# A change to a kernel

A Trainium2 kernel in raw Bass. Each change is traced through the code before it is run; then its result is given, and at the end why.

## The inputs

From the reference program:

~~~python
D_MODEL = 1024
BATCH = 1
SEQ = 256
DEPTH = 2
CHUNK = 64
N_A_LAYERS = DEPTH // 2
N_B_LAYERS = DEPTH - N_A_LAYERS
N_DENSE_LAYERS = (DEPTH + 1) // 2
N_MOE_LAYERS = DEPTH // 2
A_HEADS = 8
A_HEAD_DIM = D_MODEL // A_HEADS
A_WIDTH = A_HEADS * A_HEAD_DIM
A_CONV = 4
A_IN_COLS = 4 * A_WIDTH + 2 * A_HEADS
B_Q_HEADS = 16
B_KV_HEADS = 4
B_HEAD_DIM = 64
B_GROUP = B_Q_HEADS // B_KV_HEADS
WINDOW = 128
WINDOW_CHUNKS = WINDOW // CHUNK
BAND = (WINDOW_CHUNKS + 1) * CHUNK
REL_BUCKETS = 32
REL_MAX_DIST = 128
D_FF = 2816
N_EXPERTS = 8
TOP_K = 2
D_FF_EXPERT = 3584
MOE_BLOCK = 256
EPS = 1e-6
kernel_name = "hybrid_yoco_deltanet_swa_sink_moe"
_drawn_inputs = setup_inputs
def setup_inputs(seed: int = 0) -> dict:
    key = jax.random.key(seed)
    ks = iter(jax.random.split(key, 32))
    f32 = jnp.float32
    def nrm(shape, scale):
        return jax.random.normal(next(ks), shape, f32) * scale
    def gain(shape):
        return 1.0 + nrm(shape, 0.02)
    dt = jnp.exp(jax.random.uniform(next(ks), (N_A_LAYERS, A_HEADS), f32,
                                    math.log(1e-3), math.log(1e-1)))
    return {
        "x": nrm((BATCH, SEQ, D_MODEL), 1.0),
        "attn_norm_w": gain((DEPTH, D_MODEL)),
        "ffn_norm_w": gain((DEPTH, D_MODEL)),
        "a_w_in": nrm((N_A_LAYERS, D_MODEL, A_IN_COLS), D_MODEL ** -0.5),
        "a_conv_w": nrm((N_A_LAYERS, A_CONV, 3 * A_WIDTH), A_CONV ** -0.5),
        "a_a_log": jnp.log(jax.random.uniform(next(ks), (N_A_LAYERS, A_HEADS), f32, 1.0, 16.0)),
        "a_dt_bias": dt + jnp.log(-jnp.expm1(-dt)),
        "a_onorm_w": gain((N_A_LAYERS, A_HEAD_DIM)),
        "a_w_out": nrm((N_A_LAYERS, A_WIDTH, D_MODEL), A_WIDTH ** -0.5),
        "kv_norm_w": gain((D_MODEL,)),
        "w_kv": nrm((D_MODEL, 2 * B_KV_HEADS * B_HEAD_DIM), D_MODEL ** -0.5),
        "b_w_q": nrm((N_B_LAYERS, D_MODEL, B_Q_HEADS * B_HEAD_DIM), D_MODEL ** -0.5),
        "b_sinks": nrm((N_B_LAYERS, B_Q_HEADS), 0.5),
        "b_w_o": nrm((N_B_LAYERS, B_Q_HEADS * B_HEAD_DIM, D_MODEL), (B_Q_HEADS * B_HEAD_DIM) ** -0.5),
        "rel_bias": nrm((REL_BUCKETS, B_Q_HEADS), 0.5),
        "ffn_w_gate": nrm((N_DENSE_LAYERS, D_MODEL, D_FF), D_MODEL ** -0.5),
        "ffn_w_up": nrm((N_DENSE_LAYERS, D_MODEL, D_FF), D_MODEL ** -0.5),
        "ffn_w_down": nrm((N_DENSE_LAYERS, D_FF, D_MODEL), D_FF ** -0.5),
        "moe_router": nrm((N_MOE_LAYERS, D_MODEL, N_EXPERTS), D_MODEL ** -0.5),
        "moe_w_gate": nrm((N_MOE_LAYERS, N_EXPERTS, D_MODEL, D_FF_EXPERT), D_MODEL ** -0.5),
        "moe_w_up": nrm((N_MOE_LAYERS, N_EXPERTS, D_MODEL, D_FF_EXPERT), D_MODEL ** -0.5),
        "moe_w_down": nrm((N_MOE_LAYERS, N_EXPERTS, D_FF_EXPERT, D_MODEL), D_FF_EXPERT ** -0.5),
        "final_norm_w": gain((D_MODEL,)),
    }
def setup_inputs(seed=0):
    import zlib
    import numpy as np
    out = dict(_drawn_inputs(seed))
    spreads = {}
    factors = {'kv_norm_w': 4.477, 'b_sinks': 40.213, 'final_norm_w': 7.971}
    for name, (base, spread) in spreads.items():
        noise = np.random.default_rng([zlib.crc32(name.encode()), seed]).standard_normal(out[name].shape)
        drawn = base * np.exp(spread * noise) if base else spread * noise
        out[name] = __import__('jax').numpy.asarray(drawn.astype(out[name].dtype))
    for name, factor in factors.items():
        out[name] = (out[name] * factor).astype(out[name].dtype)
    return out
~~~

## The kernel

This version passes the check below. Parts that the changes do not touch are left out, as marked.

~~~python
import math
from contextlib import ExitStack
import numpy as np
import concourse.bass as bass
from concourse import mybir
F32 = mybir.dt.float32
F32R = mybir.dt.float32r
I32 = mybir.dt.int32
U32 = mybir.dt.uint32
ALU = mybir.AluOpType
ACT = mybir.ActivationFunctionType
AX = mybir.AxisListType
P = 128
T, D = 256, 1024
NT, KT = T // P, D // P
# ... lines 16 to 18 left out
JP = H // 2
# ... lines 20 to 26 left out
FF, FS = 2816, 256
E, TOPK = 8, 2
FE, ES = 3584, 512
NF, NE = FF // FS, FE // ES
# ... lines 31 to 85 left out
        self.eng, self.sem, self.base, self.n = eng, sem, 0, 0
# ... lines 87 to 96 left out
def trunk(nc, ins, consts, cat, out):
    ctx = ExitStack()
    with ctx:
        def sb(name, shape, dt=F32):
            return ctx.enter_context(nc.sbuf_tensor(name, shape, dt))
        def sem(name):
            return ctx.enter_context(nc.semaphore(name))
# ... lines 104 to 107 left out
        h = sb("h", [P, NT, D])
# ... lines 109 to 112 left out
        xn_space = sb("xn_space", [P, NT * D + 16])
        xn = nc.alloc_sbuf_tensor_at("xn", [P, NT, D], F32, offset=xn0)
        rows = [sb(f"norm_row{k}", [P, D]) for k in range(2)]
# ... lines 116 to 122 left out
        ws0 = -(-nc.sbuf_base // 64) * 64
        ws = nc.alloc_sbuf_tensor_at("ws", [P, 28672], F32, offset=ws0)
        def rounded(name, words, at):
            return nc.alloc_sbuf_tensor_at(name, [P, words], F32R, offset=at)
        whi = [rounded(f"weights_hi{k}", 4096, ws0 + 4 * o_) for k, o_ in enumerate((20480, 16384, 8192))]
        wlo = [rounded(f"weights_lo{k}", 4096, ws0 + 4 * o_) for k, o_ in enumerate((24576, 12288, 4096))]
        first_chunk = nc.alloc_sbuf_tensor_at("first_chunk", [P, KT * ES], F32, offset=ws0 + 4 * 24576)
        qhi = [rounded(f"qkv_hi{k}", 4096, ws0 + 4 * o_) for k, o_ in enumerate((11776, 16896))]
        qlo = [rounded(f"qkv_lo{k}", 4096, slot0 + 4 * k * KT * 512) for k in range(3)]
        x0h = rounded("qkv_x_hi", KT * T, ws0 + 4 * 24064)
        x0l = rounded("qkv_x_lo", KT * T, xn0)
        last_hi = rounded("last_down_hi", 2048, ws0 + 4 * 18432)
        last_lo = rounded("last_down_lo", 2048, ws0 + 4 * 10240)
        last_hTh = rounded("last_hidden_hi", 512, ws0 + 4 * 14336)
        last_hTl = rounded("last_hidden_lo", 512, ws0 + 4 * 22528)
        hTh = rounded("hidden_hi", 512, ws0 + 4 * 1024)
        hTl = rounded("hidden_lo", 512, ws0 + 4 * 1536)
        end_hTh = rounded("end_hidden_hi", 512, xn0 + 4 * D)
# ... lines 141 to 146 stand in the diff
        xn_rows = nc.dram_tensor("xn_rows", (T + P, D), F32, kind="Internal").ap()
        h_rows = nc.dram_tensor("h_rows", (T + P, D), F32, kind="Internal").ap()
        bias_rows = nc.dram_tensor("bias_rows", (QH, RELS + 1), F32, kind="Internal")
        def K(name):
            o, n = cat[name]
# ... lines 152 to 162 left out
        def rstd_of(k):
            return k if k < 3 else k - 1
# ... lines 165 to 168 left out
        g8 = [view(s, 0, KT, 512) for s in slot]
        d4 = [view(s, 0, 4, D) for s in slot]
# ... lines 171 to 197 left out
        gT = xn[:, :, :].rearrange("p t (h c) -> p (t h) c", c=T)
# ... lines 199 to 211 left out
        PT = view(ws, 2304, T)
        ye = view(ws, 2560, D)
        sel = view(ws, 3584, NT, E)
        slot_rhs = view(ws, 3600, NT, 2)
        xg_e = xn[:, 0, :]
        ss = view(sm, 352, 5, NT, 2)
        rs = view(sm, 12, 6, NT)
# ... lines 219 to 256 left out
        wi = view(sm, 640, NT, ITEMS + 2)
        posc = view(sm, 690, NT)
        wcur = view(sm, 692, NT)
        half = view(sm, 694, 2)
        den2 = view(sm, 696, NT, 1)
# ... lines 262 to 268 stand in the diff
        s_xta, s_xtv = sem("s_xta"), sem("s_xtv")
        s_xth, s_xtl = sem("s_xth"), sem("s_xtl")
        q_hi, q_lo, q_lop, s_x0h, s_x0l = (sem(n) for n in ("q_hi", "q_lo", "q_lop", "s_x0h", "s_x0l"))
        s_h = sem("s_h")
        w_hi = [sem(f"w_hi{k}") for k in range(3)]
# ... lines 274 to 303 left out
        m_P, m_gath, m_X, m_Pt, m_PT = (sem(n) for n in ("m_P", "m_gath", "m_X", "m_Pt", "m_PT"))
        m_Xl = sem("m_Xl")
        s_rows, m_slot, m_next, m_now = (sem(n) for n in ("s_rows", "m_slot", "m_next", "m_now"))
        s_hback = sem("s_hback")
        m_rows, m_added, m_turn, m_free = (sem(n) for n in ("m_rows", "m_added", "m_turn", "m_free"))
        m_g, m_u, m_t, m_d = (sem(n) for n in ("m_g", "m_u", "m_t", "m_d"))
# ... lines 310 to 316 stand in the diff
        w_in, conv_w = ins["a_w_in"], ins["a_conv_w"]
        NATIVE = {0: 0, 2: 1, 4: 2}
        first_gate = view(slot[1], KT * FS, KT, FS)
        class Mlp:
            def __init__(self, g, u, t, d, act, hid, hT, hTl, first, cols):
                self.g, self.u, self.t, self.d, self.act, self.hid, self.hT, self.hTl = g, u, t, d, act, hid, hT, hTl
                self.first, self.cols = first, cols
        ffn = Mlp(f_g, f_u, f_t, f_d, f_act, f_hid, f_hT, f_hTl, 0, KT * FS)
# ... lines 325 to 330 stand in the diff
        block = ctx.enter_context(nc.Block())
        def cols(w, c0, n):
            return w[:, c0:c0 + n].rearrange("(k p) n -> p k n", p=P)
        @block.sync
        def _(sp):
            sp.dma_start(h[:, :, :], ins["x"][0].rearrange("(t p) d -> p t d", p=P)).then_inc(s_x, 16)
            def load(k, dst, src, free=None, count=0):
                if free is not None:
                    sp.wait_ge(free, count)
                sp.dma_start(dst, src).then_inc(loaded[k], 16)
            sp.wait_ge(s_const, 16)
# ... lines 342 to 348 stand in the diff
                elif c < 9:
                    load(c % 3, g8[c % 3], cols(w, c0, 512), s_proj, 4 * (c - 3) + 4)
                else:
                    load(c % 3, g8[c % 3], cols(w, c0, 512), s_gate_mm, 2)
            wg, wu, wd = ins["ffn_w_gate"][0], ins["ffn_w_up"][0], ins["ffn_w_down"][0]
            gf = [view(s, 0, KT, FS) for s in slot]
            df = view(slot[2], 0, 2, D)
            def ffn_gu(k, w, s, free, count):
                load(k, gf[k], w[:, bass.ds(s * FS, FS)].rearrange("(k p) n -> p k n", p=P), free, count)
# ... lines 358 to 364 stand in the diff
            with sp.Fori(2, NF) as s:
                ffn_gu(0, wg, s, w_lo[0], 2 * s)
                ffn_gu(1, wu, s, w_lo[1], 2 * s)
                ffn_d(s - 1, w_lo[2], 2 * s - 2)
            ffn_d(NF - 1, w_lo[2], 2 * NF - 2)
            load(0, g8[0], cols(ins["w_kv"], 0, 512), w_lo[0], 2 * NF)
            load(1, g8[1], cols(ins["b_w_q"][0], 0, 512), w_lo[1], 2 * NF)
            load(2, g8[2], cols(ins["b_w_q"][0], 512, 512), w_lo[2], 2 * NF)
            mg, mu, md = ins["moe_w_gate"][0], ins["moe_w_up"][0], ins["moe_w_down"][0]
            sp.wait_ge(f_g, NF)
            sp.dma_start(view(first_chunk, 0, KT, ES), cols(mg[0], 0, ES)).then_inc(s_first, 16)
            load(0, g8[0], cols(ins["b_w_o"][0], 0, 512), s_vmm2, 2)
            load(1, g8[1], cols(ins["b_w_o"][0], 512, 512), s_qmm, 2)
            load(2, d4[2], md[0][0:ES, :].rearrange("(k p) n -> p k n", p=P), s_qmm, 4)
            load(0, g8[0], cols(mg[0], ES, ES), s_aw, 3)
            load(1, g8[1], cols(mu[0], 0, ES), s_aw, 4)
            for t in range(NT):
                sp.wait_ge(s_h, 8 + 2 * t + 2)
                sp.dma_start(h_rows[t * P:(t + 1) * P, :], h[:, t, :]).then_inc(s_rows, 16)
            sp.dma_start(h_rows[T:T + P, :], h[:, 0, :]).then_inc(s_rows, 16)
            for t in range(NT):
                sp.wait_ge(s_xn, 4 * 3 + 2 * t + 2)
                sp.dma_start(xn_rows[t * P:(t + 1) * P, :], xn[:, t, :]).then_inc(s_rows, 16)
            sp.dma_start(xn_rows[T:T + P, :], xn[:, 0, :]).then_inc(s_rows, 16)
            load(1, g8[1], cols(mu[0], ES, ES), w_lo[1], 2 * NF + 2)
            sp.wait_ge(s_items, 1)
            n_more = sp.value_load(n_item[0:1, 0:1], min_val=E - 1, max_val=ITEMS - 1)
            def e_load(i, e, e1, last):
                def gu(k, w, x, f, s):
                    load(k, g8[k], w[bass.ds(x, 1), :, bass.ds(f * ES, ES)].rearrange("e (k p) n -> p (e k) n", p=P),
# ... lines 395 to 399 left out
                with sp.Fori(2, NE) as f:
                    gu(0, mg, e, f, i * NE + f)
                    gu(1, mu, e, f, i * NE + f)
                    dn(f - 1, i * NE + (f - 1))
                if not last:
                    gu(0, mg, e1, 0, i * NE + NE)
                    gu(1, mu, e1, 0, i * NE + NE)
                if last:
                    load(0, d4[0],
                         md[bass.ds(e, 1), (NE - 1) * ES:FE, :].rearrange("e (k p) n -> p (e k) n", p=P),
                         w_lo[0], i * (2 * NE) + (2 * NE + 2 * NF))
                else:
                    dn(NE - 1, i * NE + (NE - 1))
                if not last:
                    gu(0, mg, e1, 1, i * NE + (NE + 1))
                    gu(1, mu, e1, 1, i * NE + (NE + 1))
                    load(2, d4[2],
                         md[bass.ds(e1, 1), 0:ES, :].rearrange("e (k p) n -> p (e k) n", p=P),
                         w_lo[2], i * (2 * NE) + (2 * NE + 2 * NF))
            with sp.Fori(0, n_more) as i:
                e = sp.value_load(e_item[0:1, bass.ds(i, 1)], min_val=0, max_val=E - 1)
                e1 = sp.value_load(e_item[0:1, bass.ds(i + 1, 1)], min_val=0, max_val=E - 1)
                e_load(i, e, e1, False)
            e = sp.value_load(e_item[0:1, bass.ds(n_more, 1)], min_val=0, max_val=E - 1)
# ... lines 424 to 430 stand in the diff
        @block.gpsimd
        def _(pool):
            link = Chain(pool, pch)
            pool.dma_start(alog, ins["a_a_log"][0:1, :].to_broadcast([P, H])).then_inc(s_small, 16)
            pool.dma_start(dtb, ins["a_dt_bias"][0:1, :].to_broadcast([P, H])).then_inc(s_small, 16)
# ... lines 436 to 445 left out
            def norm_rstd(k):
                r = rstd_of(k)
                for t in range(NT):
                    pool.wait_ge(s_ss, 4 * r + (t + 3 if k == 5 else 2 * t + 2))
                    a = rs[:, r, t:t + 1]
                    link(pool.tensor_scalar(a, ss[:, r, t, 0:1], ss[:, r, t, 1:2], EPS, ALU.add, ALU.add))
                    pool.tensor_tensor(a, a, half2[:, 0:1], ALU.pow).then_inc(s_rstd, 1)
            pool.wait_ge(s_const, 16)
            norm_rstd(0)
            for c in range(6):
                pool.wait_ge(q_hi, 2 * c + 2 if c else 1)
                w_ = slice(2048, 4096) if c else slice(0, 2048)
                pool.tensor_tensor(qlo[c % 3][:, w_], slot[c % 3][:, w_], qhi[(c + 1) % 2][:, w_].bitcast(F32),
                                   ALU.subtract).then_inc(q_lop, 1)
# ... lines 460 to 481 left out
            pool.sem_inc(m_free, 1)
# ... lines 483 to 485 left out
            with pool.Fori(0, n_more) as i:
# ... lines 487 to 491 left out
                pool.wait_ge(m_y, i * 2 + 2)
                pool.wait_ge(m_now, i + 1)
                pool.sem_inc(m_turn, 1)
                pool.indirect_dma_start(out=h_rows[:, :],
                                        out_offset=bass.IndirectOffsetOnAxis(ap=slot_row[1][:, 0:1], axis=0),
                                        in_=ye, in_offset=None, compute_op=ALU.add).then_inc(m_added, 16)
                pool.wait_ge(m_added, i * 16 + 16)
                pool.sem_inc(m_free, 1)
# ... lines 500 to 502 left out
        def _(act):
# ... lines 504 to 506 left out
            def row_load(k):
                if k >= 4:
                    act.wait_ge(s_xn, 4 * (k - 4) + 4)
                act.dma_start(rows[k % 2][:, :], names[k].to_broadcast([P, D])).then_inc(s_row[k % 2], 16)
            def square(k, t, q, h_done=None, count=0):
                if h_done is not None:
                    act.wait_ge(h_done, count)
                act.activation(sq_junk[:, 2 * t + q, :], h[:, t, q * 512:(q + 1) * 512], ACT.Square, scale=D ** -0.5,
                               accum_out=ss[:, rstd_of(k), t, q:q + 1]).then_inc(s_ss, 1)
# ... lines 516 to 519 left out
            def turned(k, groups=range(4)):
                if k not in NATIVE:
                    for g in groups:
                        t, q = divmod(g, 2)
                        act.wait_ge(s_tp, 4 * rstd_of(k) + g + 1)
                        act.activation(view(xth, 0, KT, T)[:, 4 * q:4 * q + 4, t * P:(t + 1) * P],
                                       bank[6 + q][:, :].rearrange("p (a b) -> p a b", b=P),
                                       ACT.Copy).then_inc(s_xth, 1)
                    return
                for g in (g for g in groups if g % 2 == 0):
                    act.wait_ge(s_tp, 4 * rstd_of(k) + g + 1)
                    act.activation(xt[:, 0:4, (g // 2) * P:(g // 2 + 1) * P],
                                   bank[6][:, :].rearrange("p (a b) -> p a b", b=P), ACT.Copy).then_inc(s_xta, 1)
            def q_round(c, j):
# ... lines 534 to 537 left out
                w_ = slice(2048 * j, 2048 * j + 2048)
                act.activation(qhi[(c + 1) % 2][:, w_], slot[c % 3][:, w_], ACT.Copy).then_inc(q_hi, 1)
            sq_junk = view(ws, 0, 4, 512)
            n0 = cat["minus_half"][0] + cat["minus_half"][1]
            act.dma_start(cst[:, 0:n0], consts[:, 0:n0]).then_inc(s_const, 16)
            row_load(0)
            act.dma_start(convrow[0:96, :], conv_w[0].rearrange("j (t c) -> (j t) c", c=P)).then_inc(s_cwin, 16)
            act.dma_start(wtail, w_in[0][:, 4 * D:4 * D + 16].rearrange("(k p) n -> p k n", p=P)).then_inc(s_tlin, 16)
            for t in range(NT):
# ... lines 547 to 553 stand in the diff
                act.wait_ge(s_xta, t + 1)
                act.wait_ge(s_xtv, t + 1)
                act.activation(view(x0h, 0, KT, T)[:, :, t * P:(t + 1) * P], xt[:, :, t * P:(t + 1) * P],
                               ACT.Copy).then_inc(s_x0h, 1)
            def conv_silu(n):
# ... lines 559 to 562 left out
            def first_tap(n):
# ... lines 564 to 573 left out
                act.activation(conv[:, n % 2, :], bank[n % 4][:, 0:T], ACT.Copy,
                               scale=cw[:, 72 + ct:73 + ct]).then_inc(s_tap, 1)
# ... lines 576 to 582 left out
            act.activation(beta, tail[:, :, 0:JP], ACT.Exp, scale=-1.0).then_inc(s_bexp, 1)
# ... lines 584 to 614 left out
            for lv in range(1, LEVELS):
                for g in range(2):
                    n = 2 * lv + g
                    act.wait_ge(s_X, n + 1)
                    act.activation(xs[:, g * 8:(g + 1) * 8, :], bank[g][:, :].rearrange("p (a b) -> p a b", b=C),
                                   ACT.Copy).then_inc(s_xs, 1)
            for g in range(2):
                act.wait_ge(s_wmm, g + 1)
                for par in range(2):
                    act.activation(wT[:, 8 * g:8 * g + 8, par, :], bank[2 + par][:, :].rearrange("p (a b) -> p a b", b=C),
                                   ACT.Copy).then_inc(s_w, 1)
# ... lines 626 to 629 left out
            for n in range(1, NC):
# ... lines 631 to 634 left out
                for j in range(JP):
                    a = act.activation(o2[:, j, :], bank[2][:, j * DH:(j + 1) * DH], ACT.Copy,
                                       scale=egq[:, n * JP + j:n * JP + j + 1])
# ... lines 638 to 641 left out
            def w_round(m, k, s, freed=None, count=0, to=None):
                n = m.cols // 2
# ... lines 644 to 646 left out
                if freed is not None:
                    act.wait_ge(freed, count)
                for j in range(2):
                    act.activation(hi[:, j * n:(j + 1) * n], slot[k][:, j * n:(j + 1) * n],
                                   ACT.Copy).then_inc(w_hi[k], 1)
# ... lines 652 to 658 stand in the diff
            squares(1, s_h, 0, [1])
            turned(1, (2, 3))
            row_load(4)
            row_load(5)
            def silu(m, s, first=False):
# ... lines 664 to 667 left out
            def hid_round(m, s, to=hTh):
                act.wait_ge(m.t, s + 1)
                act.activation(to[:, :], bank[2][:, :], ACT.Copy).then_inc(m.hT, 1)
            def f_hid_round(s, last=False):
                act.wait_ge(f_hid, s + 1)
                if not last:
                    act.wait_ge(f_d, s)
                act.activation((last_hTh if last else hTh)[:, :], hid, ACT.Copy).then_inc(f_hT, 1)
            def rounds(m, s, extra=None, more=True, down=True, between=None, last=False):
# ... lines 677 to 681 left out
                if more or last:
# ... lines 683 to 705 left out
            def fold(i):
                act.wait_ge(loaded[i], 16 * (PRE_A[i] + 1))
                for kt in range(KT):
                    a = act.activation(g8[i][:, kt, :], g8[i][:, kt, :], ACT.Copy, scale=wcol[min(i, 1)][:, kt:kt + 1])
# ... lines 710 to 719 left out
            act.activation(kN.rearrange("p a b -> p (a b)"), bank[0][:, :], ACT.Copy).then_inc(s_kT, 1)
            kT4 = kT2.rearrange("p (j par) t -> p j par t", par=2)
            own, other = (view(bank[b], 0, 2, T) for b in (0, 1))
            for par in range(2):
                act.activation(kT4[par * C:par * C + C, :, par, :], own[par * C:par * C + C, :, :], ACT.Copy)
            act.wait_ge(s_kmm, 2)
            for par in range(2):
                a = act.activation(kT4[C - par * C:P - par * C, :, par, :], other[C - par * C:P - par * C, :, :],
                                   ACT.Copy)
            a.then_inc(s_kT, 1)
            def queries(g):
                act.wait_ge(s_qmm, g + 1)
                act.activation(qT2[:, 2 * g:2 * g + 2, :], bank[3 + g % 2][:, :].rearrange("p (a b) -> p a b", b=T),
                               ACT.Copy, scale=HD ** -0.5).then_inc(s_qT, 1)
# ... lines 734 to 747 left out
            for g in range(PAIRS // 2):
                for n in range(NC):
# ... lines 750 to 755 left out
                    if nk == 1 or w == P:
                        act.activation(dst[0:w, 0:2 * nk, :], src[0:w, 0:2 * nk, :], ACT.Copy).then_inc(s_pTc, 2)
                    else:
                        act.activation(dst[:, 0:2, :], src[:, 0:2, :], ACT.Copy).then_inc(s_pTc, 1)
                        act.activation(dst[0:w, 2:4, :], src[0:w, 2:4, :], ACT.Copy).then_inc(s_pTc, 1)
# ... lines 761 to 764 left out
            act.wait_ge(s_first, 16)
            for j in range(2):
                w_ = slice(2048 * j, 2048 * j + 2048)
                act.activation(whi[0][:, w_], first_chunk[:, w_], ACT.Copy).then_inc(w_hi[0], 1)
# ... lines 769 to 772 left out
            act.activation(gt[:, :, 1], gt[:, :, 1], ACT.Exp).then_inc(s_ge, 1)
            w_round(moe, 1, 0)
            def gathered(n):
                for q in range(2):
                    act.wait_ge(m_gath, n * 2 + (q + 1))
# ... lines 778 to 790 stand in the diff
                s0 = i * NE
                rounds(moe, s0 + 1)
                rounds(moe, s0 + 2, extra=turned_back if last else None)
                with act.Fori(3, NE - 1) as f:
                    rounds(moe, s0 + f)
                rounds(moe, s0 + (NE - 1), between=None if last else lambda: gathered(i + 1), more=not last,
                       down=not last, last=last)
                if not last:
                    rounds(moe, s0 + NE, extra=lambda: out_half(i))
# ... lines 800 to 806 left out
            with act.Fori(0, n_more) as i:
                e_pass(i, False)
            e_pass(n_more, True)
            hid_round(moe, n_more * NE + (NE - 1), end_hTh)
            out_half(n_more, True)
# ... lines 812 to 817 stand in the diff
            def norm_x(k, t):
                r = rstd_of(k)
                if t == 0 and k != 2:
                    dve.wait_ge(s_row[k % 2], 16 * (k // 4 + 1))
                dve.wait_ge(s_rstd, 2 * r + t + 1)
                if k == 2:
                    for q in range(2):
                        c = slice(q * 512, (q + 1) * 512)
                        dve.tensor_scalar(xn[:, t, c], h[:, t, c], rs[:, r, t:t + 1], None, ALU.mult).then_inc(s_xn, 1)
                    return
                for q in range(2):
                    c = slice(q * 512, (q + 1) * 512)
                    dve.scalar_tensor_tensor(out=xn[:, t, c], in0=h[:, t, c], scalar=rs[:, r, t:t + 1],
                                             in1=rows[k % 2][:, c], op0=ALU.mult, op1=ALU.mult).then_inc(s_xn, 1)
            def norm_xn(k):
                for t in range(NT):
                    norm_x(k, t)
            def turned(k, tiles=range(NT)):
                for g in (2 * t + 1 for t in tiles):
                    dve.wait_ge(s_tp, 4 * rstd_of(k) + g + 1)
                    dve.tensor_copy(xt[:, 4:8, (g // 2) * P:(g // 2 + 1) * P],
                                    bank[7][:, :].rearrange("p (a b) -> p a b", b=P)).then_inc(s_xtv, 1)
            norm_xn(0)
            turned(0)
            def q_rest(c, j):
                dve.wait_ge(q_hi, 2 * c + j + 1)
                w_ = slice(2048 * j, 2048 * j + 2048)
                dve.tensor_tensor(qlo[c % 3][:, w_], slot[c % 3][:, w_], qhi[(c + 1) % 2][:, w_].bitcast(F32),
                                  ALU.subtract).then_inc(q_lo, 1)
            for t in range(NT):
                dve.wait_ge(s_x0h, t + 1)
                v = lambda x: view(x, 0, KT, T)[:, :, t * P:(t + 1) * P]
                dve.tensor_tensor(v(x0l), xt[:, :, t * P:(t + 1) * P], v(x0h).bitcast(F32),
                                  ALU.subtract).then_inc(s_x0l, 1)
# ... lines 852 to 875 left out
            for hp in range(2):
                r = slice(hp * C, hp * C + C)
# ... lines 878 to 888 left out
            for hp in range(2):
                r = slice(hp * C, hp * C + C)
# ... lines 891 to 909 left out
            for g in range(4):
# ... lines 911 to 921 left out
                us = slice(4 * g, 4 * g + 4)
# ... lines 923 to 930 left out
            for b in range(4):
                dve.wait_ge(s_gram, b + 1)
                us = slice(4 * b, 4 * b + 4)
# ... lines 934 to 941 left out
            for g in range(2):
                us = slice(8 * g, 8 * g + 8)
                link(dve.tensor_tensor(tT[:, us, :], eye, um[0][:, us, :], ALU.subtract))
            for g in range(4):
                dve.wait_ge(s_kvt, g + 5)
                us = slice(4 * g, 4 * g + 4)
                dve.tensor_tensor(vb[:, us, :], bank[[5, 7][g % 2]][:, :].rearrange("p (a b) -> p a b", b=DH),
                                  wide(bf[:, us], DH), ALU.mult).then_inc(s_kvs, 1)
            for lv in range(LEVELS):
                for g in range(2):
                    us = slice(8 * g, 8 * g + 8)
                    if lv == 0:
                        dve.wait_ge(s_X, g + 1)
                        dve.tensor_tensor(tm[:, us, :], eye, bank[g][:, :].rearrange("p (a b) -> p a b", b=C),
                                          ALU.subtract).then_inc(s_T, 1)
                    else:
                        dve.wait_ge(s_DD, 2 * (lv - 1) + g + 1)
                        if lv < LEVELS - 1:
                            t_ = half_cols(tm[:, us, :], lv, 0)
                            link(dve.tensor_tensor(t_, t_, half_cols(bank[2 + g][:, :].rearrange("p (a b) -> p a b", b=C),
                                                                     lv, 0), ALU.subtract))
                        t_ = half_cols(tT[:, us, :], lv, 1)
                        dve.tensor_tensor(t_, t_, half_cols(bank[[4, 6][g]][:, :].rearrange("p (a b) -> p a b", b=C),
                                                            lv, 1), ALU.subtract).then_inc(s_T, 1)
# ... lines 966 to 981 left out
            def scale_out(n):
                us = slice(n * JP, n * JP + JP)
# ... lines 984 to 986 left out
            def gate_out(n):
                tok = slice(n * C, n * C + C)
# ... lines 989 to 992 left out
            for n in range(1, NC):
                for hf in range(2):
                    js = slice(2 * hf, 2 * hf + 2)
                    dve.wait_ge(s_vmm, 2 * (n - 1) + hf + 1)
                    dve.tensor_tensor(vnew[:, js, :], u[:, n * JP + 2 * hf:n * JP + 2 * hf + 2, :],
                                      bank[hf][:, 0:2 * DH].rearrange("p (a b) -> p a b", b=DH),
                                      ALU.subtract).then_inc(s_v, 1)
                if n < NC - 1:
                    for hf in range(2):
                        dve.wait_ge(s_smm, 2 * n + hf + 1)
                        for j in range(2 * hf, 2 * hf + 2):
                            for hp in range(2):
                                c0 = 32 + 16 * hp + n * JP + j
# ... lines 1006 to 1025 left out
            def add_half(t, q, sem_in, base, banks):
                dve.wait_ge(sem_in, base + 2 * t + q + 1)
                hs = h[:, t, q * 512:q * 512 + 512]
                dve.tensor_tensor(hs, hs, bank[banks[2 * t + q]][:, :], ALU.add).then_inc(s_h, 1)
# ... lines 1030 to 1033 left out
            def w_rest(m, k, s, hi=None, to=None):
                n = m.cols // 2
                hi, to = (whi[k], wlo[k]) if to is None else (hi, to)
                for j in range(2):
                    dve.wait_ge(w_hi[k], s * 2 + (2 * m.first + j + 1))
                    c = slice(j * n, j * n + n)
                    dve.tensor_tensor(to[:, c], slot[k][:, c], hi[:, c].bitcast(F32),
                                      ALU.subtract).then_inc(w_lo[k], 1)
# ... lines 1042 to 1044 left out
            def x_rest(t):
                for q in range(2):
                    dve.wait_ge(s_xth, 2 * t + q + 1)
                    v = lambda x: view(x, 0, KT, T)[:, 4 * q:4 * q + 4, t * P:(t + 1) * P]
                    dve.tensor_tensor(v(xtl), bank[6 + q][:, :].rearrange("p (a b) -> p a b", b=P),
                                      v(xth).bitcast(F32), ALU.subtract).then_inc(s_xtl, 1)
# ... lines 1051 to 1054 left out
            for j in range(2):
                dve.wait_ge(w_hi[0], j + 1)
                dve.tensor_tensor(view(wlo[0], 1024 * j, 4, FS), first_gate[:, 4 * j:4 * j + 4, :],
                                  view(whi[0], 1024 * j, 4, FS).bitcast(F32), ALU.subtract).then_inc(w_lo[0], 1)
# ... lines 1059 to 1069 left out
            def hid_rest(m, s, hi=hTh, to=hTl):
                dve.wait_ge(m.hT, s + 1)
                dve.tensor_tensor(to[:, :], bank[2][:, :], hi[:, :].bitcast(F32), ALU.subtract).then_inc(m.hTl, 1)
            def f_hid_rest(s, hi=hTh, to=hTl):
                dve.wait_ge(f_hT, s + 1)
                dve.wait_ge(f_hid, s + 1)
                dve.tensor_tensor(to[:, :], hid, hi[:, :].bitcast(F32), ALU.subtract).then_inc(f_hTl, 1)
            def rests(m, s, extra=None, more=True, down=True, between=None, last=False):
# ... lines 1078 to 1084 left out
                if last:
# ... lines 1086 to 1126 left out
            def masked_scores(g):
# ... lines 1128 to 1130 left out
                for n in range(NC):
# ... lines 1132 to 1134 left out
                    for j in range(2):
                        r, c0 = 2 * n + j, score_at[n][1] + j * L
                        i_ = dve.tensor_tensor_reduce(out=sc[b][:, r, k0:k1], in0=bank[score_at[n][0]][:, c0:c0 + L],
                                                      in1=bias[:, 2 * g + j, b0:b0 + L], scale=1.0,
# ... lines 1139 to 1167 left out
            link(dve.memset(wcur, 0.0))
            for j in range(2):
                dve.wait_ge(w_hi[0], 2 * NF + j + 1)
                w_ = slice(2048 * j, 2048 * j + 2048)
                dve.tensor_tensor(wlo[0][:, w_], first_chunk[:, w_], whi[0][:, w_].bitcast(F32),
                                  ALU.subtract).then_inc(w_lo[0], 1)
            def top_two(t):
                dve.wait_ge(s_log, t + 1)
                dve.wait_ge(s_rstd, 2 * rstd_of(4) + t + 1)
                link(dve.tensor_scalar(logit[:, t, :], bank[4][:, t * 8:t * 8 + 8], rs[:, rstd_of(4), t:t + 1], None,
# ... lines 1178 to 1194 left out
            dve.tensor_tensor(gt[:, :, 1], top8[:, :, 1], top8[:, :, 0], ALU.subtract).then_inc(s_gd, 1)
# ... lines 1196 to 1201 left out
            dve.tensor_tensor(slot_rhs[:, :, 0], K("token"), pos[:, :, 0], ALU.subtract).then_inc(m_P, 1)
# ... lines 1203 to 1211 left out
            def one_hot(n):
# ... lines 1213 to 1216 left out
                dve.tensor_tensor(slot_rhs[:, :, 0], K("token"), posc, ALU.subtract).then_inc(m_P, 1)
# ... lines 1218 to 1222 left out
            def advance(i):
                dve.wait_ge(m_free, i + 1)
# ... lines 1225 to 1228 left out
            def gathered(n):
                for q in range(2):
                    dve.wait_ge(m_X, n * 2 + (q + 1))
                    c = slice(q * 512, (q + 1) * 512)
                    dve.tensor_tensor(xel[:, c], bank[5 + q][:, :], xeh[:, c].bitcast(F32),
                                      ALU.subtract).then_inc(m_Xl, 1)
            def scattered(n, half_):
                if half_ == 0:
                    dve.wait_ge(s_hback, 16)
                    link(dve.tensor_copy(wcur, wi[:, :, bass.ds(n, 1)].rearrange("p a b -> p (a b)")))
                for t in range(NT):
# ... lines 1240 to 1253 stand in the diff
                def second():
                    advance(i)
                    slots(i + 1)
                rests(moe, s0 + 1, extra=None if last else lambda: one_hot(i + 1))
                rests(moe, s0 + 2, extra=None if last else second)
                with dve.Fori(3, NE - 1) as f:
                    rests(moe, s0 + f)
                rests(moe, s0 + (NE - 1), between=None if last else lambda: gathered(i + 1), more=not last,
                      down=not last, last=last)
                if not last:
                    rests(moe, s0 + NE, extra=lambda: out_half(i))
# ... lines 1265 to 1295 left out
                e_pass(i, False)
            link.end(n_more)
            e_pass(n_more, True)
            hid_rest(moe, n_more * NE + (NE - 1), end_hTh, end_hTl)
            out_half(n_more, True)
# ... lines 1301 to 1307 stand in the diff
            def turn(k, tiles=range(NT)):
                for t in tiles:
                    for q in range(2):
                        if k == 4:
                            pe.wait_ge(s_h, 8 + 2 * t + q + 1)
                        else:
                            pe.wait_ge(s_xn, 4 * k + 2 * t + q + 1)
# ... lines 1315 to 1318 left out
                        for j in range(4):
                            kt = 4 * q + j
                            m = pe.transpose(bank[6 + q][:, j * P:(j + 1) * P],
                                             (h if k == 4 else xn)[:, t, kt * P:(kt + 1) * P], ident)
# ... lines 1323 to 1347 left out
            def product(dst, ah, al, bh, bl, start, stop):
                pe.matmul(dst, ah, bh, start=start, stop=False, skip_group_check=True)
                pe.matmul(dst, ah, bl, start=False, stop=False, skip_group_check=True)
                return pe.matmul(dst, al, bh, start=False, stop=stop, skip_group_check=True)
            def qkv_tile(c, j, half):
                wh, wl = view(qhi[(c + 1) % 2], 0, KT, 512), view(qlo[c % 3], 0, KT, 512)
                xh_, xl_ = view(x0h, 0, KT, T), view(x0l, 0, KT, T)
                col = slice(j * P, (j + 1) * P)
# ... lines 1356 to 1374 left out
            def gate(c, t):
# ... lines 1376 to 1379 left out
                for hh in range(2):
                    for kt in range(KT):
                        m = pe.matmul(b[:, hh * T:hh * T + T], g8[c % 3][:, kt, (2 * t + hh) * P:(2 * t + hh + 1) * P],
# ... lines 1383 to 1426 left out
            for b in range(4):
                for j in range(JP):
                    for hp in range(2):
                        c = slice(hp * C, hp * C + C)
# ... lines 1431 to 1454 left out
            for lv in range(LEVELS):
                for g in range(2):
# ... lines 1457 to 1459 left out
                    for j in range(8):
                        for par in range(2):
                            r = slice(par * C, par * C + C)
# ... lines 1463 to 1467 left out
                for g in range(2):
                    pe.wait_ge(s_xs, 2 * (lv - 1) + g + 1)
                    us = slice(8 * g, 8 * g + 8)
# ... lines 1471 to 1473 left out
                    for j in range(8):
                        for par in range(2):
                            r = slice(par * C, par * C + C)
# ... lines 1477 to 1483 left out
            def chunk_tail(n, new):
                for hf in range(2):
# ... lines 1486 to 1489 left out
                    for j in range(2 * hf, 2 * hf + 2):
                        for hp in range(2):
                            r, (b, c0) = slice(hp * C, hp * C + C), (added_to[hf][hp], j % 2) if n else (5 + 2 * hp, j)
# ... lines 1493 to 1646 left out
            for t in range(NT):
# ... lines 1648 to 1652 left out
                tok = slice(t * P, (t + 1) * P)
                for j in range(2):
                    for kt in range(KT):
                        m = pe.matmul(bank[0][:, j * T + t * P:j * T + (t + 1) * P], g8[0][:, kt, j * P:(j + 1) * P],
                                      xt[:, kt, tok], start=kt == 0, stop=kt == KT - 1, skip_group_check=True)
# ... lines 1658 to 1662 left out
                for kt in range(KT):
                    m = pe.matmul(vm[:, 0:T], xt[:, kt, tok],
                                  g8[0][:, kt, KVH * HD:2 * KVH * HD], start=kt == 0, stop=kt == KT - 1)
# ... lines 1666 to 1670 left out
            def query(g):
# ... lines 1672 to 1676 left out
                for j in range(2):
                    c = slice((2 * (g % 2) + j) * P, (2 * (g % 2) + j + 1) * P)
                    for kt in range(KT):
                        m = pe.matmul(bank[3 + g % 2][:, j * T:(j + 1) * T], g8[k][:, kt, c], xt[:, kt, :],
                                      start=kt == 0, stop=kt == KT - 1)
                m.then_inc(s_qmm, 1)
            def scores(g):
                pe.wait_ge(s_qT, g + 1)
                for n in range(NC):
                    k0, k1 = max(0, n - 2) * C, (n + 1) * C
                    L, (b, c0) = k1 - k0, score_at[n]
                    if g and n != 1:
                        pe.wait_ge(s_scb, 4 * (g - 1) + max(n, 1) + 1)
                    for j in range(2):
                        for hp in range(2):
                            r = slice(hp * C, hp * C + C)
                            m = pe.matmul(bank[b][r, c0 + j * L:c0 + (j + 1) * L], qT2[r, 2 * g + j, n * C:(n + 1) * C],
# ... lines 1694 to 1727 left out
            def merge(t, kts, halves=range(2)):
                first, last = kts[0] == 0, kts[-1] == KT - 1
                for q in halves:
                    if first:
                        pe.wait_ge(loaded[q], 16 * (PRE_A[q] + 2))
                    for kt in kts:
                        m = pe.matmul(bank[2 * t + q][:, :], oT[:, kt, t * P:(t + 1) * P], g8[q][:, kt, :],
                                      start=first and kt == kts[0], stop=last and kt == kts[-1],
                                      skip_group_check=True)
                    if last:
# ... lines 1738 to 1780 left out
            pe.matmul(bank[4][:, 0:16], K("before"), sel.rearrange("p a b -> p (a b)"), start=True, stop=False,
                      skip_group_check=True)
            pe.matmul(bank[4][:, 8:16], K("ones"), sel[:, 0, :], start=False, stop=True,
                      skip_group_check=True).then_inc(s_posmm, 1)
            pe.matmul(bank[3][:, 0:8], K("ones"), sel[:, 1, :], start=False, stop=True)
            def first_gather():
                pe.wait_ge(s_xn, 4 * 3 + 4)
                for q in range(2):
                    for j in range(4):
                        kt = 4 * q + j
                        for t in range(NT):
                            m = pe.matmul(bank[5 + q][:, j * P:(j + 1) * P], xn[:, t, kt * P:(kt + 1) * P],
# ... lines 1793 to 1803 left out
                for q in range(2):
                    for j in range(4):
                        kt = 4 * q + j
                        m = pe.transpose(bank[5 + q][:, j * P:(j + 1) * P], xg_e[:, kt * P:(kt + 1) * P], ident)
                    m.then_inc(m_gath, 1)
# ... lines 1809 to 1822 stand in the diff
                    m = pe.transpose(bank[7][:, t * P:(t + 1) * P], Pm[:, t, :], ident)
                m.then_inc(m_Pt, 1)
            eh, el = view(xeh, 0, KT, P), view(xel, 0, KT, P)
            def e_proj(k, s, done, free=None, rows=None):
# ... lines 1827 to 1829 left out
                for kt in range(KT):
                    if kt % 4 == 0 and rows is not None:
                        pe.wait_ge(rows, kt // 4 + 1)
# ... lines 1833 to 1842 left out
            def e_last(s):
                pe.wait_ge(m_hTl, s + 1)
                wh, wl = view(whi[0], 0, 4, D), view(wlo[0], 0, 4, D)
                for q in range(2):
                    for j in range(4):
                        if j % 2 == 0:
                            pe.wait_ge(w_lo[0], s * 2 + (2 + 2 * NF + j // 2 + 1))
                        c, b = slice(j * P, (j + 1) * P), slice(q * 512, (q + 1) * 512)
                        m = product(bank[3 + q][:, :], end_hTh[:, c], end_hTl[:, c], wh[:, j, b], wl[:, j, b],
                                    False, j == 3)
                    m.then_inc(m_d, 1)
            def e_down(s, start, stop, between=None):
                k = 2
                pe.wait_ge(m_hTl, s + 1)
                wh, wl = view(whi[k], 0, 4, D), view(wlo[k], 0, 4, D)
                for j in range(4):
# ... lines 1859 to 1862 left out
                    for q in range(2):
                        c, b = slice(j * P, (j + 1) * P), slice(q * 512, (q + 1) * 512)
                        m = product(bank[3 + q][:, :], hTh[:, c], hTl[:, c], wh[:, j, b], wl[:, j, b],
                                    start and j == 0, stop and j == 3)
                m.then_inc(m_d, 1)
# ... lines 1868 to 1874 left out
            def e_pass(i, last):
                s0 = i * NE
                def second():
                    if last:
# ... lines 1879 to 1883 left out
                with pe.Fori(3, NE - 1) as f:
                    e_step(s0 + f)
                if last:
                    e_step(s0 + (NE - 1), inside=lambda: e_turn(s0 + (NE - 1)))
                    e_last(s0 + (NE - 1))
                else:
                    e_step(s0 + (NE - 1), lambda: turn_rows(i))
                if not last:
                    pe.wait_ge(m_Xl, i * 2 + 4)
                    e_step(s0 + NE, stop=True)
# ... lines 1894 to 1896 left out
            e_proj(0, 0, m_g, rows=m_Xl)
# ... lines 1898 to 1903 left out
            for half_ in range(2):
                scatter(n_more, half_)
def kernel(**inputs):
# ... lines 1907 to 1917 left out
    out = nc.dram_tensor("out", (1, T, D), F32, kind="ExternalOutput").ap()
    trunk(nc, aps, consts, at, out)
    return run(nc, [arrays], core_ids=[0]).results[0]["out"]
~~~

## The check

Each version is built for the chip and then run in the instruction-level simulator with its race detector on. The run must end, and the outputs must be finite and agree with the reference within bounds. A version can fail by a data race, a semaphore race, a deadlock, NaN or inf, wrong values, a read of memory that it has not written, or a refusal by the build. The simulator fills memory that was never written with NaN and refuses most reads of bytes that still belong to an earlier tile.

## Change 1, to the kernel above

~~~diff
--- before.py
+++ after.py
@@ -141,6 +141,9 @@
         end_hTl = rounded("end_hidden_lo", 512, xn0 + 4 * (D + 512))
         xth = rounded("x_hi", KT * T, xt0)
         xtl = rounded("x_lo", KT * T, ws0 + 4 * 2048)
+        y_hi = rounded("y_hi", 512, ws0 + 4 * 16384)
+        y_lo = rounded("y_lo", 512, ws0 + 4 * 12288)
+        PTr = rounded("scatter_ones", T, ws0 + 4 * 2304)
         xeh = rounded("expert_x_hi", KT * P, xt0)
         xel = rounded("expert_x_lo", KT * P, xt0 + 4 * KT * P)
         bank = [ctx.enter_context(nc.psum_tensor(f"bank{k}", [P, 512], F32)) for k in range(8)]
@@ -262,7 +265,7 @@
         cnt = view(sm, 700, 8)
         cntx = view(sm, 708, 8)
         s_const, s_small, s_relb = sem("s_const"), sem("s_small"), sem("s_relb")
-        s_x, s_w0 = sem("s_x"), sem("s_w0")
+        s_x, s_first_g = sem("s_x"), sem("s_first_g")
         s_row = [sem("s_row0"), sem("s_row1")]
         loaded = [sem(f"loaded{k}") for k in range(3)]
         s_ss, s_rstd, s_xn, s_tp = sem("s_ss"), sem("s_rstd"), sem("s_xn"), sem("s_tp")
@@ -310,7 +313,7 @@
         m_hTl = sem("m_hTl")
         m_act, m_hid, m_hT, m_y, m_sc, m_h = (sem(n) for n in ("m_act", "m_hid", "m_hT", "m_y", "m_sc", "m_h"))
         s_out = sem("s_out")
-        s_first, s_first_f = sem("s_first"), sem("s_first_f")
+        s_first, s_xa = sem("s_first"), sem("s_xa")
         PRE = [3, 3, 3]
         PRE_A = [n + NF for n in PRE]
         PRE_M = [PRE_A[0] + 1, PRE_A[1] + 2, PRE_A[2] + 1]
@@ -325,6 +328,7 @@
         moe = Mlp(m_g, m_u, m_t, m_d, m_act, m_hid, m_hT, m_hTl, NF, KT * ES)
         turned_to = (5, 7, 6, 1)
         added_to = ((5, 7), (6, 3))
+        scatter_at = (5, 6, 0, 1)
         score_at = [(0, 0), (0, 128), (1, 0), (2, 0)]
         def half_cols(ap, lv, odd):
             return ap.rearrange("p u (a two b) -> p u a two b", two=2, b=1 << lv)[:, :, :, odd, :]
@@ -342,7 +346,7 @@
             for c in range(10):
                 w, c0 = (w_in[0], 512 * COLS[c]) if c < 8 else (ins["a_w_out"][0], 512 * (c - 8))
                 if c == 0:
-                    sp.dma_start(g8[0][:, 0:4, :], cols(w[0:D // 2], c0, 512)).then_inc(s_w0, 16)
+                    sp.dma_start(g8[0][:, 0:4, :], cols(w[0:D // 2], c0, 512)).then_inc(s_first_g, 16)
                     load(0, g8[0][:, 4:8, :], cols(w[D // 2:D], c0, 512))
                 elif c < 3:
                     load(c, g8[c], cols(w, c0, 512))
@@ -358,7 +362,7 @@
             def ffn_d(s, free, count):
                 load(2, df, wd[bass.ds(s * FS, FS), :].rearrange("(k p) n -> p k n", p=P), free, count)
             ffn_gu(1, wu, 0, s_wmm, 2)
-            sp.dma_start(first_gate, cols(wg, 0, FS)).then_inc(s_first_f, 16)
+            sp.dma_start(first_gate, cols(wg, 0, FS)).then_inc(s_first_g, 16)
             ffn_gu(1, wu, 1, w_lo[1], 2)
             ffn_d(0, s_wo_mm, 3)
             ffn_gu(0, wg, 1, s_wo_mm, 4)
@@ -424,7 +428,7 @@
             e_load(n_more, e, e, True)
             for t in range(NT):
                 for q in range(2):
-                    sp.wait_ge(s_xn, 4 * 4 + 2 * t + q + 1)
+                    sp.wait_ge(*((s_xn, 4 * 4 + NT + t + 1), (s_xa, t + 1))[q])
                     sp.dma_start(out[0, t * P:(t + 1) * P, q * 512:(q + 1) * 512],
                                  xn[:, t, q * 512:(q + 1) * 512]).then_inc(s_out, 16)
             sp.wait_ge(s_out, 16 * 2 * NT)
@@ -547,7 +551,7 @@
                 for q in range(2):
                     square(0, t, q, s_x, 16)
             turned(0, (0, 1))
-            act.wait_ge(s_w0, 16)
+            act.wait_ge(s_first_g, 16)
             act.activation(qhi[1][:, 0:2048], slot[0][:, 0:2048], ACT.Copy).then_inc(q_hi, 1)
             turned(0, (2, 3))
             for t in range(NT):
@@ -652,7 +656,7 @@
             squares(1, s_h, 0, [0])
             w_round(ffn, 1, 0)
             turned(1, (0, 1))
-            act.wait_ge(s_first_f, 16)
+            act.wait_ge(s_first_g, 32)
             for j in range(2):
                 act.activation(view(whi[0], 1024 * j, 4, FS), first_gate[:, 4 * j:4 * j + 4, :],
                                ACT.Copy).then_inc(w_hi[0], 1)
@@ -778,13 +782,16 @@
                     act.activation(xeh[:, q * 512:(q + 1) * 512], bank[5 + q][:, :], ACT.Copy).then_inc(m_X, 1)
             def turned_back():
                 act.wait_ge(m_Pt, 1)
-                act.activation(PT, bank[7][:, 0:T], ACT.Copy).then_inc(m_PT, 1)
+                act.activation(PTr[:, :], bank[7][:, 0:T], ACT.Copy).then_inc(m_PT, 1)
             def out_half(i, last=False):
                 act.wait_ge(m_d, i * NE + NE)
-                act.wait_ge(m_free, i + 1)
                 if last:
-                    act.activation(ye[:, 0:512], bank[3][:, :], ACT.Copy).then_inc(m_PT, 1)
+                    act.activation(y_hi[:, :], bank[3][:, :], ACT.Copy).then_inc(m_PT, 1)
+                    act.wait_ge(m_free, i + 1)
+                    act.wait_ge(m_d, i * NE + (NE + 1))
+                    act.activation(ye[:, 512:D], bank[4][:, :], ACT.Copy).then_inc(m_PT, 1)
                 else:
+                    act.wait_ge(m_free, i + 1)
                     act.wait_ge(m_now, i + 1)
                     act.activation(ye[:, 0:512], bank[3][:, :], ACT.Copy, scale=w_now).then_inc(m_y, 1)
             def e_pass(i, last):
@@ -812,6 +819,11 @@
             for q in range(2):
                 for t in range(NT):
                     square(5, t, q, m_h, 2 * q + t + 1)
+            for t in range(NT):
+                act.wait_ge(s_xn, 4 * 4 + t + 1)
+                act.wait_ge(s_rstd, 2 * rstd_of(5) + t + 1)
+                act.activation(xn[:, t, 512:D], xn[:, t, 512:D], ACT.Copy,
+                               scale=rs[:, rstd_of(5), t:t + 1]).then_inc(s_xa, 1)
         @block.vector
         def _(dve):
             link = Chain(dve, vch)
@@ -1240,14 +1252,14 @@
                     q = 2 * half_ + t
                     dve.wait_ge(m_sc, q + 1)
                     hs = h[:, t, half_ * 512:half_ * 512 + 512]
-                    dve.scalar_tensor_tensor(out=hs, in0=bank[5 + q % 2][:, :], scalar=wcur[:, t:t + 1], in1=hs,
+                    dve.scalar_tensor_tensor(out=hs, in0=bank[scatter_at[q]][:, :], scalar=wcur[:, t:t + 1], in1=hs,
                                              op0=ALU.mult, op1=ALU.add).then_inc(m_h, 1)
             def out_half(i, last=False):
-                dve.wait_ge(m_d, i * NE + (NE + 1 if last else NE))
                 if last:
-                    dve.wait_ge(m_free, i + 1)
-                    dve.tensor_copy(ye[:, 512:D], bank[4][:, :]).then_inc(m_y, 1)
+                    dve.wait_ge(m_PT, 2)
+                    dve.tensor_tensor(y_lo[:, :], bank[3][:, :], y_hi[:, :].bitcast(F32), ALU.subtract).then_inc(m_y, 1)
                 else:
+                    dve.wait_ge(m_d, i * NE + NE)
                     dve.tensor_scalar(ye[:, 512:D], bank[4][:, :], w_now, None, ALU.mult).then_inc(m_y, 1)
             def e_pass(i, last):
                 s0 = i * NE
@@ -1301,7 +1313,14 @@
             for half_ in range(2):
                 scattered(n_more + 1, half_)
             dve.wait_ge(m_h, 4)
-            norm_xn(5)
+            dve.wait_ge(s_row[1], 16 * 2)
+            for t in range(NT):
+                dve.tensor_tensor(xn[:, t, 512:D], h[:, t, 512:D], rows[1][:, 512:D], ALU.mult).then_inc(s_xn, 1)
+            r = rstd_of(5)
+            for t in range(NT):
+                dve.wait_ge(s_rstd, 2 * r + t + 1)
+                dve.scalar_tensor_tensor(out=xn[:, t, 0:512], in0=h[:, t, 0:512], scalar=rs[:, r, t:t + 1],
+                                         in1=rows[1][:, 0:512], op0=ALU.mult, op1=ALU.mult).then_inc(s_xn, 1)
         @block.tensor
         def _(pe):
             ident = K("ident")
@@ -1809,14 +1828,16 @@
             def scatter(i, half_):
                 if half_ == 0:
                     pe.wait_ge(m_PT, 2)
+                    pe.wait_ge(m_y, i * 2 + 1)
+                    for t in range(NT):
+                        b, c = bank[scatter_at[t]][:, :], slice(t * P, (t + 1) * P)
+                        pe.matmul(b, PTr[:, c], y_hi[:, :], start=True, stop=False, skip_group_check=True)
+                        pe.matmul(b, PTr[:, c], y_lo[:, :], start=False, stop=True, skip_group_check=True).then_inc(m_sc, 1)
                 else:
-                    pe.wait_ge(m_y, i * 2 + 1)
-                for t in range(NT):
-                    q = 2 * half_ + t
-                    if half_:
-                        pe.wait_ge(m_h, q - 1)
-                    pe.matmul(bank[5 + q % 2][:, :], PT[:, t * P:(t + 1) * P], ye[:, half_ * 512:(half_ + 1) * 512],
-                              start=True, stop=True).then_inc(m_sc, 1)
+                    pe.wait_ge(m_PT, 3)
+                    for t in range(NT):
+                        pe.matmul(bank[scatter_at[2 + t]][:, :], PTr[:, t * P:(t + 1) * P].bitcast(F32), ye[:, 512:D],
+                                  start=True, stop=True).then_inc(m_sc, 1)
             def turn_back(i):
                 pe.wait_ge(m_next, i * 2 + 2)
                 for t in range(NT):
~~~

### Trace

1. Hunks in order.
- Three F32R tensors: `y_hi` at word 16384 of `ws`, `y_lo` at 12288, `PTr` at 2304 (256 words).
- `s_w0` and `s_first_f` become `s_first_g`, awaited at 16 and then 32; the freed name becomes `s_xa`.
- `scatter_at = (5, 6, 0, 1)` gives each scatter its own bank.
- Final stores wait on `s_xn` for the left half and `s_xa` for the right.
- ScalarE: `turned_back` writes `PTr`. The last `out_half` writes `y_hi`, then `ye[:, 512:D]`. A final in-place scale of `xn[:, t, 512:D]` is added.
- VectorE: the last `out_half` writes `y_lo`; `scattered` reads the new banks; the final norm is split.
- TensorE: `scatter` uses two F32R matmuls per tile for half 0 and one F32 matmul per tile for half 1.

2. `s_first_g`. Can the wait for 16 be met by the second DMA? That DMA follows `ffn_gu(1, wu, 0, s_wmm, 2)` on the sync queue. `s_wmm` comes from TensorE work that follows TensorE's waits for `xs`, which ScalarE writes after its `act.wait_ge(s_first_g, 16)`. So the second 16 cannot start until the first has arrived and been consumed. The Trainium skill's DMA page warns about two in-flight DMAs sharing one semaphore; here only one is in flight. The 32 then means both have landed.

3. Space under `y_hi`: words 16384..16896, the start of `whi[1]` (16384..20480). `y_lo`: 12288..12800, the start of `wlo[1]`. Is TensorE still reading up weights there? ScalarE first waits `m_d >= i*NE + NE`. With NE = 7, `e_down` gives one increment for each of slices 0..5, so 6, and `e_last` gives one per `q`, so 7 and 8. Value 7 is the end of bank 3 in `e_last`, issued after the last `e_step`, which holds the last up product. The skill's TensorE page says matmuls complete in program order, so those reads are over. `e_last` itself reads `whi[0]` (20480..) and `wlo[0]` (24576..), plus `end_hTh` and `end_hTl` in `xn`. No overlap.

4. Can a later rounding overwrite `y_hi` or `y_lo`? `out_half(n_more, True)` is after `e_pass(n_more, True)` and `hid_round` on ScalarE, and at the same place on VectorE. `sq_junk` covers words 0..2047, `PTr` 2304..2559, `ye` 2560..3583. All are disjoint.

5. `PTr`: written by `turned_back`, the first `m_PT` increment, at the bytes where `PT` was. Scatter reads it after `m_PT >= 2`. Both readers use the new name, the second with `.bitcast(F32)`. The one-hot entries are 0 or 1, so rounding leaves them exact. `y_hi` and `y_lo` are written as F32R outputs, the same hi/lo split as the other products, so the sum keeps the precision.

6. Bank 3: ScalarE reads it for `y_hi` and increments `m_PT` to 2. VectorE waits `m_PT >= 2`, then reads bank 3 and `y_hi`; that wait also carries ScalarE's `m_d` wait for bank 3. TensorE meanwhile writes bank 4 for `q = 1`. ScalarE reads bank 4 only after `m_d` reaches 8. No two engines meet in one bank. The `tensor_tensor` has one PSUM input and one SBUF input, which is legal.

7. `ye[:, 512:D]` in the last pass: could pass n_more-1's accumulating DMA still be reading `ye`? ScalarE waits `m_free >= n_more + 1`. The pool gives one at the start and one after each `m_added`, so the value means all those DMAs landed. VectorE lost its `m_free` wait but no longer writes `ye`.

8. `m_y`. Each earlier pass gives 2, one from ScalarE and one from VectorE, so 2*n_more, then VectorE's single one makes 2*n_more + 1, matching `pe.wait_ge(m_y, i * 2 + 1)`. VectorE may now add it while the pool still waits for 2*n_more. Can it stand in for a missing ScalarE increment? It follows `m_PT >= 2`, which follows ScalarE's earlier `out_half` on its own FIFO queue. Value 2*n_more therefore still implies all of the earlier increments, and an early surplus only keeps a true wait true.

9. Scatter banks. Half 0 uses 5 and 6, as before; those banks' expert readers fed `m_Xl`, awaited by TensorE. Half 1 uses 0 and 1. The exact banks of `e_proj` are in left-out lines, but any ScalarE or VectorE read of the last projection precedes `hid_round` and `hid_rest`, which feed `m_hTl` and `e_last`, hence `m_PT` 3 and `m_y`. `turn_back` uses bank 7. Each scatter has its own bank, so the removed `pe.wait_ge(m_h, q - 1)` guarded a reuse that no longer happens. Every bank's first matmul has `start=True`; the lo matmul adds to it.

10. `m_sc`: increments come on the lo matmul for q = 0, 1 and on the single matmul for q = 2, 3. VectorE waits 1, 2, 3, 4 and reads `bank[scatter_at[q]]`, i.e. 5, 6, 0, 1. `m_h` order stays (half 0: t 0, 1; half 1: t 0, 1), which the squares' `2 * q + t + 1` expects.

11. Final norm. `s_xn` is 16 before. The first loop makes 17 and 18 (unscaled right halves), the second 19 and 20. ScalarE waits 17 and 18, plus `s_rstd` 2*4 + t + 1, then scales in place and raises `s_xa`. Sync waits `16 + NT + t + 1` = 19, 20 for the left halves and `s_xa` 1, 2 for the right. The product h * w * rstd is unchanged. The row wait 32 equals 16 * (5 // 4 + 1).

12. `xn[:, 1, :]` holds `end_hTh` and `end_hTl`. VectorE overwrites it after `m_h >= 4`, after the scatters, after `e_last`. ScalarE runs all four squares before waiting on `s_xn`; the pool's `norm_rstd(5)` needs `s_ss` only. Is there a cycle? VectorE's right halves need no rstd, and the left halves need only the pool, so none. TensorE half 1 needs `m_PT` 3, which needs `m_free` and `m_d` 8, both earlier events.

13. Weighing: the riskiest new access is `y_hi` and `y_lo` over the live area of `whi[1]` and `wlo[1]`, closed by `act.wait_ge(m_d, i * NE + NE)` and then `m_PT >= 2`. Next is the early `m_y` increment, which the ScalarE chain orders after the earlier ones. Banks 0 and 1 rest partly on unprinted lines, but the dependency chain covers them. The forecast is a pass.

Verdict before the run: it passes the check (chance of passing: 83 in 100).

### Result

The version passed the check. It also gave the right result on a Trainium2 chip.

## Why change 1 passed

A near version read memory that it had not written, or went out of bounds:

~~~text
RuntimeError: Attempt to read data for sbuf tensor ws_54 (id: 25) accessed memory that's potentially conflicting with
  - scatter_ones_81 (line 126, 
~~~

From that version to this one:

~~~diff
--- before.py
+++ after.py
@@ -1837,5 +1837,5 @@
                     pe.wait_ge(m_PT, 3)
                     for t in range(NT):
-                        pe.matmul(bank[scatter_at[2 + t]][:, :], PT[:, t * P:(t + 1) * P], ye[:, 512:D],
+                        pe.matmul(bank[scatter_at[2 + t]][:, :], PTr[:, t * P:(t + 1) * P].bitcast(F32), ye[:, 512:D],
                                   start=True, stop=True).then_inc(m_sc, 1)
             def turn_back(i):
~~~

`PTr = rounded("scatter_ones", T, ws0 + 4 * 2304)` occupies exactly the bytes of `PT = view(ws, 2304, T)`: words 2304 to 2559 of `ws`, under a second tensor name. `turned_back` now writes `PTr[:, :]` instead of `PT`. Every later read must therefore use the new tensor, including half 1 of `scatter`, which stays in F32.

The near version moved half 0 but left `PT[:, t * P:(t + 1) * P]` in the half-1 matmul. Its message refuses a read through `ws` because those bytes conflict with `scatter_ones`. That names both tensors, and the differing line is the only one changed. The deciding rule comes from the check and the message: most reads of bytes that still belong to another tile are refused, even at the same address.

In this version `PTr[:, t * P:(t + 1) * P].bitcast(F32)` reads under the writer's name, and the bitcast keeps an F32 operand beside the F32 `ye`. Order was not at issue: `pe.wait_ge(m_PT, 3)` follows the `PTr` write in both versions. `ye` starts at word 2560, just past `PTr`. The near version would address the same bytes on a chip, so a harmless chip run is likely there; not run.

The trace in hindsight. The forecast was right. Step 5 decided it: "Both readers use the new name, the second with `.bitcast(F32)`". Recounted: NE = 3584 / 512 = 7, so six `e_down` increments and two from `e_last` give 8; `s_xn` goes from 16 to 17, 18, 19, 20; `PTr` ends at word 2559.

Step 13 ranked the `y_hi` and `y_lo` overlays as riskiest; the near run shows the shared bytes of `PT` and `PTr` were the closer edge. Step 9 rested on left-out lines of `e_proj` for banks 0 and 1, and step 2 on left-out lines between `xs` and `s_wmm`. The simulator result settles both doubts for the checker; a right chip result is reported separately.

To carry over. When a write moves to a second tensor laid over the same bytes, check that each later read of those bytes also uses the new tensor's name, with a bitcast where the old dtype is still wanted.
